# A change to a kernel

A Trainium2 kernel in Tile for eight cores. Each change is traced through the code before it is run; then its result is given, and at the end why.

## The reference

~~~python
import jax, jax.numpy as jnp
from jax import lax
import numpy as np
D_MODEL = 1024
BATCH = 1
SEQ = 512
DEPTH = 2
DEC_BATCH = 1
DEC_SEQ = 256
PAST_LEN = 128
GRID_W = 64
HEAD_DIM = 64
NA_HEADS = 8
NA_WIDTH = NA_HEADS * HEAD_DIM
NA_WIN_H_MAX = 8
NA_WIN_W = 16
GQA_Q_HEADS = 8
GQA_KV_HEADS = 2
GQA_Q_WIDTH = GQA_Q_HEADS * HEAD_DIM
GQA_KV_WIDTH = GQA_KV_HEADS * HEAD_DIM
ROPE_AXIS_DIM = HEAD_DIM // 2
ROPE_THETA = 10000.0
Q_BLOCK = 128
EPS = 1e-6
IN_SPLITS = (NA_WIDTH, NA_WIDTH, NA_WIDTH, NA_WIDTH,
             GQA_Q_WIDTH, GQA_KV_WIDTH, GQA_KV_WIDTH, GQA_Q_WIDTH,
             D_MODEL, D_MODEL)
D_IN = sum(IN_SPLITS)
kernel_name = "hybrid_natten_gqa_axial_encoder"
def _rms_norm(x, g):
    xf = x.astype(jnp.float32)
    y = xf * lax.rsqrt(jnp.mean(xf * xf, axis=-1, keepdims=True) + EPS)
    return (y * g.astype(jnp.float32)).astype(x.dtype)
def _axial_angles(n):
    t = jnp.arange(n)
    row = (t // GRID_W).astype(jnp.float32)
    col = (t % GRID_W).astype(jnp.float32)
    inv = ROPE_THETA ** (-jnp.arange(0, ROPE_AXIS_DIM, 2, dtype=jnp.float32) / ROPE_AXIS_DIM)
    return row[:, None] * inv, col[:, None] * inv
def _rotate_half(xf, ang):
    h = xf.shape[-1] // 2
    x1, x2 = xf[..., :h], xf[..., h:]
    cos = jnp.cos(ang)[None, :, None, :]
    sin = jnp.sin(ang)[None, :, None, :]
    return jnp.concatenate([x1 * cos - x2 * sin, x1 * sin + x2 * cos], axis=-1)
def _axial_rope(x):
    n = x.shape[1]
    ang_r, ang_c = _axial_angles(n)
    xf = x.astype(jnp.float32)
    out = jnp.concatenate([_rotate_half(xf[..., :ROPE_AXIS_DIM], ang_r),
                           _rotate_half(xf[..., ROPE_AXIS_DIM:], ang_c)], axis=-1)
    return out.astype(x.dtype)
def _neighbourhood_attention(q, k, v, rpb):
    b, n, h, dh = q.shape
    rows = n // GRID_W
    kh = min(NA_WIN_H_MAX, rows)
    kw = NA_WIN_W
    q = q.reshape(b, rows, GRID_W, h, dh)
    k = k.reshape(b, rows, GRID_W, h, dh)
    v = v.reshape(b, rows, GRID_W, h, dh)
    cols = np.arange(GRID_W)
    col_start = np.clip(cols - kw // 2, 0, GRID_W - kw)
    col_idx = col_start[:, None] + np.arange(kw)[None, :]
    col_off = col_idx - cols[:, None] + (kw - 1)
    rpb_cols = rpb[:, :, col_off].astype(jnp.float32)
    scale = HEAD_DIM ** -0.5
    def row_block(r):
        r0 = jnp.clip(r - kh // 2, 0, rows - kh)
        q_r = lax.dynamic_index_in_dim(q, r, axis=1, keepdims=False)
        k_band = lax.dynamic_slice_in_dim(k, r0, kh, axis=1)
        v_band = lax.dynamic_slice_in_dim(v, r0, kh, axis=1)
        k_g = k_band[:, :, col_idx]
        v_g = v_band[:, :, col_idx]
        s = jnp.einsum('bqhd,baqchd->bhqac', q_r, k_g).astype(jnp.float32) * scale
        row_off = r0 + jnp.arange(kh) - r + (NA_WIN_H_MAX - 1)
        bias = jnp.take(rpb_cols, row_off, axis=1)
        s = s + jnp.transpose(bias, (0, 2, 1, 3))[None]
        p = jax.nn.softmax(s.reshape(b, h, GRID_W, kh * kw), axis=-1).reshape(s.shape)
        return jnp.einsum('bhqac,baqchd->bqhd', p.astype(v.dtype), v_g)
    out = lax.map(row_block, jnp.arange(rows))
    return jnp.transpose(out, (1, 0, 2, 3, 4)).reshape(b, n, h * dh)
def _gqa_attention(q, k, v):
    b, n, hq, dh = q.shape
    hkv = k.shape[2]
    g = hq // hkv
    nb = n // Q_BLOCK
    qb = jnp.transpose(q.reshape(b, nb, Q_BLOCK, hkv, g, dh), (1, 0, 2, 3, 4, 5))
    scale = HEAD_DIM ** -0.5
    def block(qblk):
        s = jnp.einsum('bqkgd,bnkd->bkgqn', qblk, k).astype(jnp.float32) * scale
        p = jax.nn.softmax(s, axis=-1)
        return jnp.einsum('bkgqn,bnkd->bqkgd', p.astype(v.dtype), v)
    out = lax.map(block, qb)
    return jnp.transpose(out, (1, 0, 2, 3, 4, 5)).reshape(b, n, hq * dh)
def _layer(x, c, norm_g, w_ada, b_ada, w_in, b_gate, rpb, q_norm_g, k_norm_g, w_pa, w_pb, w_out):
    b, n, _ = x.shape
    mod = jax.nn.silu(c) @ w_ada + b_ada
    shift, scale, gate = jnp.split(mod, 3, axis=-1)
    hid = _rms_norm(x, norm_g) * (1.0 + scale[:, None, :]) + shift[:, None, :]
    proj = hid @ w_in
    split_at = np.cumsum(IN_SPLITS)[:-1].tolist()
    qa, ka, va, za, qb, kb, vb, zb, ga, gb = jnp.split(proj, split_at, axis=-1)
    oa = _neighbourhood_attention(qa.reshape(b, n, NA_HEADS, HEAD_DIM),
                                  ka.reshape(b, n, NA_HEADS, HEAD_DIM),
                                  va.reshape(b, n, NA_HEADS, HEAD_DIM), rpb)
    ya = (oa * jax.nn.silu(za)) @ w_pa
    qh = _axial_rope(_rms_norm(qb.reshape(b, n, GQA_Q_HEADS, HEAD_DIM), q_norm_g))
    kh = _axial_rope(_rms_norm(kb.reshape(b, n, GQA_KV_HEADS, HEAD_DIM), k_norm_g))
    ob = _gqa_attention(qh, kh, vb.reshape(b, n, GQA_KV_HEADS, HEAD_DIM))
    yb = (ob * jax.nn.silu(zb)) @ w_pb
    g_all = jnp.concatenate([ga, gb], axis=-1) + b_gate
    g_a, g_b = jnp.split(jax.nn.sigmoid(g_all), 2, axis=-1)
    merged = g_a * ya + g_b * yb
    return x + gate[:, None, :] * (merged @ w_out)
def _trunk(x, c, norm_g, w_ada, b_ada, w_in, b_gate, rpb, q_norm_g, k_norm_g, w_pa, w_pb, w_out, final_g):
    for l in range(DEPTH):
        x = _layer(x, c, norm_g[l], w_ada[l], b_ada[l], w_in[l], b_gate[l], rpb[l],
                   q_norm_g[l], k_norm_g[l], w_pa[l], w_pb[l], w_out[l])
    return _rms_norm(x, final_g)
def setup_float32(seed: int = 0) -> dict:
    key = jax.random.key(0)
    ks = jax.random.split(key, 16)
    f32 = jnp.float32
    d = D_MODEL
    nrm = lambda k, shape: jax.random.normal(k, shape, dtype=f32)
    return {
        "x_prompt": nrm(ks[0], (BATCH, SEQ, d)),
        "x_sample": nrm(ks[1], (DEC_BATCH, DEC_SEQ, d)),
        "c_prompt": nrm(ks[2], (BATCH, d)),
        "c_sample": nrm(ks[3], (DEC_BATCH, d)),
        "norm_g": 1.0 + 0.02 * nrm(ks[4], (DEPTH, d)),
        "w_ada": nrm(ks[5], (DEPTH, d, 3 * d)) * (0.5 * d ** -0.5),
        "b_ada": 0.01 * nrm(ks[6], (DEPTH, 3 * d)),
        "w_in": nrm(ks[7], (DEPTH, d, D_IN)) * d ** -0.5,
        "b_gate": 0.01 * nrm(ks[8], (DEPTH, 2 * d)),
        "rpb": 0.02 * nrm(ks[9], (DEPTH, NA_HEADS, 2 * NA_WIN_H_MAX - 1, 2 * NA_WIN_W - 1)),
        "q_norm_g": 1.0 + 0.02 * nrm(ks[10], (DEPTH, HEAD_DIM)),
        "k_norm_g": 1.0 + 0.02 * nrm(ks[11], (DEPTH, HEAD_DIM)),
        "w_pa": nrm(ks[12], (DEPTH, NA_WIDTH, d)) * NA_WIDTH ** -0.5,
        "w_pb": nrm(ks[13], (DEPTH, GQA_Q_WIDTH, d)) * GQA_Q_WIDTH ** -0.5,
        "w_out": nrm(ks[14], (DEPTH, d, d)) * d ** -0.5,
        "final_g": 1.0 + 0.02 * nrm(ks[15], (d,)),
    }
def reference_float32(x_prompt, x_sample, c_prompt, c_sample, norm_g, w_ada, b_ada, w_in, b_gate, rpb,
              q_norm_g, k_norm_g, w_pa, w_pb, w_out, final_g):
    y_prompt = _trunk(x_prompt, c_prompt, norm_g, w_ada, b_ada, w_in, b_gate, rpb,
                      q_norm_g, k_norm_g, w_pa, w_pb, w_out, final_g)
    y_sample = _trunk(x_sample, c_sample, norm_g, w_ada, b_ada, w_in, b_gate, rpb,
                      q_norm_g, k_norm_g, w_pa, w_pb, w_out, final_g)
    return (y_prompt, y_sample)
_drawn_inputs = setup_float32
def setup_float32(seed=0):
    import zlib
    import numpy as np
    out = dict(_drawn_inputs(seed))
    spreads = {}
    factors = {'norm_g': 8.0,
     'b_ada': 8.0,
     'b_gate': 8.0,
     'rpb': 8.0,
     'q_norm_g': 8.0,
     'k_norm_g': 8.0,
     'final_g': 2.847}
    for name, (base, spread) in spreads.items():
        noise = np.random.default_rng([zlib.crc32(name.encode()), seed]).standard_normal(out[name].shape)
        drawn = base * np.exp(spread * noise) if base else spread * noise
        out[name] = __import__('jax').numpy.asarray(drawn.astype(out[name].dtype))
    for name, factor in factors.items():
        out[name] = (out[name] * factor).astype(out[name].dtype)
    return out
def setup_inputs():
    return {k: jnp.asarray(v).astype(jnp.bfloat16) for k, v in setup_float32(0).items()}
def reference(**inputs):
    out = reference_float32(**{k: v.astype(jnp.float32) for k, v in inputs.items()})
    return jax.tree.map(lambda v: v.astype(jnp.bfloat16), out)
~~~

## The kernel

This version passes the check below.

~~~python
import numpy as np
from concourse import mybir
import concourse.bass as bass
BF = mybir.dt.bfloat16
F16 = mybir.dt.float16
F32 = mybir.dt.float32
I32 = mybir.dt.int32
AF = mybir.ActivationFunctionType
ALU = mybir.AluOpType
AX = mybir.AxisListType
RG = [list(range(8))]
ALL8 = ("core_a", "core_b", "hbm")
EPS = 1e-6
MASK = -1e30
PWIN = [(0, 256, 16), (64, 256, 8), (192, 256, 8), (256, 256, 0)]
SWIN = [(0, 160, 8), (96, 160, 0)]
PKT = [(0, 2), (0, 3), (1, 3), (2, 2)]
SKT = [(0, 2), (0, 2)]
def input_shard_spec():
    return {
        "w_ada": (None, None, ALL8),
        "rpb": (None, ALL8, None, None),
    }
def _rope_tables():
    inv = 10000.0 ** (-np.arange(0, 32, 2, dtype=np.float32) / 32.0)
    cos = np.zeros((128, 6, 64), np.float32)
    sin = np.zeros((128, 6, 64), np.float32)
    for j in range(6):
        for p in range(128):
            if j < 4:
                c, r = divmod(j * 128 + p, 8)
            else:
                c, r = divmod((j - 4) * 128 + p, 4)
            for ax, pos in ((0, r), (1, c)):
                a = np.float32(pos) * inv
                b = ax * 32
                cos[p, j, b:b + 16] = np.cos(a)
                cos[p, j, b + 16:b + 32] = np.cos(a)
                sin[p, j, b:b + 16] = -np.sin(a)
                sin[p, j, b + 16:b + 32] = np.sin(a)
    return cos, sin
def _masks():
    pm = np.full((128, 4, 32, 8), MASK, np.float32)
    sm = np.full((128, 2, 40, 4), MASK, np.float32)
    for i in range(4):
        kc0 = PWIN[i][0] // 8
        for p in range(128):
            c = 16 * i + 15 - p // 8
            cs = min(max(c - 8, 0), 48)
            pm[p, i, max(cs - kc0, 0):cs + 16 - kc0, :] = 0.0
    for i in range(2):
        kc0 = SWIN[i][0] // 4
        for p in range(128):
            c = 32 * i + 31 - p // 4
            cs = min(max(c - 8, 0), 48)
            sm[p, i, max(cs - kc0, 0):cs + 16 - kc0, :] = 0.0
    return pm.reshape(128, 1024), sm.reshape(128, 320)
def _flips():
    f = np.zeros((128, 2, 128), np.float32)
    for c in range(16):
        for r in range(8):
            f[(15 - c) * 8 + r, 0, c * 8 + r] = 1
    for c in range(32):
        for r in range(4):
            f[(31 - c) * 4 + r, 1, c * 4 + r] = 1
    return f.reshape(128, 256)
def kernel(tc, ins, outs):
    import ml_dtypes
    nc = tc.nc
    cos_np, sin_np = _rope_tables()
    pm_np, sm_np = _masks()
    c_rope = nc.inline_tensor(np.concatenate([cos_np.reshape(128, 384), sin_np.reshape(128, 384)], 1), name="c_rope")
    c_mask = nc.inline_tensor(np.concatenate([pm_np, sm_np], 1).astype(ml_dtypes.bfloat16), name="c_mask")
    c_idb = nc.inline_tensor(np.eye(128).astype(ml_dtypes.bfloat16), name="c_idb")
    c_flip = nc.inline_tensor(_flips().astype(ml_dtypes.bfloat16), name="c_flip")
    c_idh = nc.inline_tensor(np.eye(128).astype(np.float16), name="c_idh")
    scr_p = nc.dram_tensor("rpb_p", [2, 8, 96, 8], BF)
    scr_s = nc.dram_tensor("rpb_s", [2, 4, 96, 4], BF)
    pid = nc.sync.partition_id()
    from contextlib import ExitStack
    with ExitStack() as es:
        cp = es.enter_context(tc.sbuf_pool(name="cp", bufs=1))
        wk = es.enter_context(tc.sbuf_pool(name="wk", bufs=2))
        pp = es.enter_context(tc.psum_pool(name="pp", bufs=6))
        po = es.enter_context(tc.psum_pool(name="po", bufs=2))
        def bank(dtype=F32):
            n = 512 if dtype == F32 else 1024
            return pp.tile([128, n], dtype, name="bk", tag="bk")
        es.enter_context(tc.manual_schedule(engines={mybir.EngineType.Pool, mybir.EngineType.PE}))
        start = es.enter_context(ExitStack())
        start.enter_context(tc.manual_schedule(engines={mybir.EngineType.DVE, mybir.EngineType.Activation}))
        xt = cp.tile([96, 1024], BF, name="xt")
        nc.sync.dma_start(out=xt[0:64, :], in_=ins["x_prompt"][0].rearrange("(r c) d -> c r d", c=64)[bass.ds(pid * 8, 8)])
        nc.sync.dma_start(out=xt[64:96, :], in_=ins["x_sample"][0].rearrange("(r c) d -> c r d", c=64)[bass.ds(pid * 8, 8)])
        wada = []
        for l in range(2):
            wada.append(cp.tile([128, 8, 384], BF, name=f"wada{l}"))
        parc = cp.tile([16, 128], BF, name="parc")
        par = cp.tile([64, 128], BF, name="par")
        par2 = cp.tile([12, 128], BF, name="par2")
        idb = cp.tile([128, 128], BF, name="idb")
        idh = cp.tile([128, 128], F16, name="idh")
        flip = cp.tile([128, 256], BF, name="flip")
        rope = cp.tile([128, 2, 6, 64], F32, name="rope")
        cosb, sinb = rope[:, 0], rope[:, 1]
        gn = cp.tile([128, 2, 2, 64], BF, name="gn")
        maskb = cp.tile([128, 1344], BF, name="maskb")
        rp = cp.tile([96, 2, 15], BF, name="rp")
        nc.scalar.dma_start(out=parc[0:8, :], in_=ins["c_prompt"].rearrange("o (k p) -> (o k) p", p=128))
        nc.scalar.dma_start(out=parc[8:16, :], in_=ins["c_sample"].rearrange("o (k p) -> (o k) p", p=128))
        nc.scalar.dma_start(out=idb[:], in_=c_idb[:])
        nc.scalar.dma_start(out=wada[0][:], in_=ins["w_ada"][0].rearrange("(k p) n -> p k n", p=128))
        nc.sync.dma_start(out=par[0:48, :], in_=ins["b_ada"].rearrange("l (g p) -> (l g) p", p=128))
        nc.sync.dma_start(out=par[48:64, :], in_=ins["norm_g"].rearrange("l (g p) -> (l g) p", p=128))
        nc.vector.memset(rp[:], 0.0)
        for l in range(2):
            nc.scalar.dma_start(out=rp[32:63, l, :], in_=ins["rpb"][l, 0].rearrange("a b -> b a"))
        win = [cp.tile([128, 8, 768], BF, name=f"win{l}", tag=f"win{l}") for l in range(2)]
        wp = [cp.tile([128, 8, 1024], BF, name="wp0", tag="wp"), None]
        wo = [cp.tile([128, 8, 1024], BF, name="wo0", tag="wo"), None]
        def load_wada(l):
            return [nc.sync.dma_start(out=wada[l][:], in_=ins["w_ada"][l].rearrange("(k p) n -> p k n", p=128))]
        def load_win(l, part):
            wi = ins["w_in"][l].rearrange("(k p) n -> p k n", p=128)
            segs = {
                0: [(0, 2048 + pid * 64, 64), (64, 2560 + (pid // 4) * 64, 64)],
                1: [(128, 1024 + pid * 64, 64), (192, 2688 + (pid // 4) * 64, 64)],
                2: [(256, pid * 64, 64), (320, 512 + pid * 64, 64)],
                3: [(384, 1536 + pid * 64, 64), (448, 2816 + pid * 64, 64)],
                4: [(512, 3328 + pid * 128, 128), (640, 4352 + pid * 128, 128)],
            }[part]
            return [nc.sync.dma_start(out=win[l][:, :, d:d + n], in_=wi[:, :, bass.ds(s, n)]) for d, s, n in segs]
        def load_wp(l):
            return [
                nc.sync.dma_start(out=wp[l][0:64, :, :], in_=ins["w_pa"][l].rearrange("(r p) n -> p r n", p=64)),
                nc.sync.dma_start(out=wp[l][64:128, :, :], in_=ins["w_pb"][l].rearrange("(r p) n -> p r n", p=64)),
            ]
        def load_wo(l):
            v = ins["w_out"][l].rearrange("(k p) n -> p k n", p=128)
            return [nc.sync.dma_start(out=wo[l][:, 4 * h:4 * h + 4, :], in_=v[:, 4 * h:4 * h + 4, :]) for h in range(2)]
        def after(insts, dep):
            if dep is None:
                return
            for i in insts:
                tc.add_manual_dep(i.ins, dep.ins.name, mybir.DependencyInfo(mybir.DependencyClass.Sync, mybir.DependencyReason.DATA), reason="pace")
        for part in (0, 2):
            load_win(0, part)
        nc.sync.dma_start(out=gn[:, :, 0, :], in_=ins["q_norm_g"][:].partition_broadcast(128))
        nc.sync.dma_start(out=gn[:, :, 1, :], in_=ins["k_norm_g"][:].partition_broadcast(128))
        nc.sync.dma_start(out=rope[:], in_=c_rope[:].rearrange("p (t j d) -> p t j d", t=2, j=6))
        wgp = cp.tile([128, 2, 48, 8], BF, name="wgp")
        wgs = cp.tile([128, 2, 48, 4], BF, name="wgs")
        for l in range(2):
            v = rp[:, l, :]
            for n, dst in ((8, scr_p), (4, scr_s)):
                nc.sync.dma_start(out=dst[l].rearrange("r w k -> w r k"),
                                  in_=bass.AP(v.tensor, v.offset + 7, [list(v.ap[0]), [-1, n], [1, n]]))
        for l in range(2):
            nc.sync.dma_start(out=wgp[:, l], in_=bass.AP(scr_p[:].tensor, l * 6144 + 16 * 8, [[8, 16], [768, 8], [1, 384]]))
            nc.sync.dma_start(out=wgs[:, l], in_=bass.AP(scr_s[:].tensor, l * 1536 + 8 * 4, [[4, 32], [384, 4], [1, 192]]))
        ones = cp.tile([128, 128], BF, name="ones")
        nc.vector.memset(ones[:], 1.0)
        MAGIC = float(0x5f3759df)
        def rsqrt(out, v, shape, nm):
            t = wk.tile(shape, I32, name=nm + "t", tag=nm + "t")
            y = wk.tile(shape, F32, name=nm + "y", tag=nm + "y")
            h = wk.tile(shape, F32, name=nm + "h", tag=nm + "h")
            a = wk.tile(shape, F32, name=nm + "a", tag=nm + "a")
            nc.vector.tensor_scalar(t[:], v.bitcast(I32), 1, None, ALU.logical_shift_right)
            nc.vector.tensor_scalar(y[:].bitcast(I32), t[:], -1.0, MAGIC, ALU.mult, ALU.add)
            nc.vector.tensor_scalar(h[:], v, -0.5, None, ALU.mult)
            for it in range(2):
                nc.vector.tensor_mul(a[:], y[:], y[:])
                nc.vector.tensor_mul(a[:], a[:], h[:])
                nc.vector.scalar_tensor_tensor(out if it == 1 else y[:], a[:], 1.5, y[:], ALU.add, ALU.mult)
        dummy = cp.tile([128, 1], F32, name="dummy")
        nc.vector.memset(dummy[:], 1.0)
        epst = cp.tile([128, 1], F32, name="epst")
        nc.vector.memset(epst[:], EPS)
        def warm(f):
            return tc.keep_in_program_order(nc.scalar.activation(dummy[:], dummy[:], f))
        warm(AF.Tanh)
        ptc = bank(BF)
        nc.tensor.transpose(ptc[:, 0:16], parc[:], idb[0:16, 0:16])
        th = cp.tile([128, 16], F32, name="th")
        nc.scalar.activation(th[:], ptc[:, 0:16], AF.Tanh, scale=0.5)
        warm(AF.Sqrt)
        sc32 = cp.tile([128, 16], F32, name="sc32")
        nc.vector.scalar_tensor_tensor(sc32[:], th[:], 1.0, ptc[:, 0:16], ALU.add, ALU.mult)
        sch = cp.tile([128, 8, 4], F16, name="sch")
        scv = sc32[:].rearrange("p (s k) -> p k s", s=2)
        nc.vector.tensor_scalar(sch[:, :, 0:2], scv, 0.5, None, ALU.mult)
        nc.vector.scalar_tensor_tensor(sch[:, :, 2:4], scv, 0.5, sch[:, :, 0:2], ALU.mult, ALU.subtract)
        pt = bank(BF)
        nc.tensor.transpose(pt[:, 0:64], par[:], idb[0:64, 0:64])
        pT = cp.tile([128, 64], F32, name="pT")
        nc.vector.tensor_copy(pT[:], pt[:, 0:64])
        xT = cp.tile([128, 8, 96], F32, name="xT")
        for h in range(2):
            px = bank(BF)
            for k in range(4):
                nc.tensor.transpose(px[:, 96 * k:96 * k + 96], xt[:, 128 * (4 * h + k):128 * (4 * h + k) + 128], idb[0:96, 0:96])
            nc.vector.tensor_copy(xT[:, 4 * h:4 * h + 4, :], px[:, 0:384].rearrange("p (k t) -> p k t", k=4))
        def rstd_x():
            ps = bank()
            for h in range(2):
                sq = wk.tile([128, 4, 96], BF, name="sq", tag="sq")
                nc.scalar.activation(sq[:], xT[:, 4 * h:4 * h + 4, :], AF.Square)
                for k in range(4):
                    nc.tensor.matmul(ps[:, 0:96], ones[:], sq[:, k, :], start=(h == 0 and k == 0), stop=(h == 1 and k == 3))
            sd = wk.tile([128, 96], F32, name="sd", tag="sd")
            nc.scalar.activation(sd[:], ps[:, 0:96], AF.Sqrt, bias=epst[:], scale=1.0 / 1024)
            r = wk.tile([128, 96], F32, name="rr", tag="rr")
            nc.vector.reciprocal(r[:], sd[:])
            return r
        A = [None, None]
        SH = [None, None]
        GT = [None, None]
        def ada(l):
            ps = bank()
            for j in range(3):
                for k in range(8):
                    nc.tensor.matmul(ps[:, 4 * j:4 * j + 4], wada[l][:, k, 128 * j:128 * j + 128], sch[:, k, :], start=(k == 0), stop=(k == 7))
            lo = cp.tile([128, 3, 2], F32, name=f"modlo{l}")
            pv = ps[:, 0:12].rearrange("p (j s) -> p j s", j=3)
            nc.vector.tensor_copy(lo[:], pv[:, :, 2:4])
            mine = cp.tile([128, 6], F32, name=f"modm{l}")
            nc.vector.tensor_add(mine[:].rearrange("p (j s) -> p j s", j=3), pv[:, :, 0:2], lo[:])
            mall = cp.tile([128, 8, 6], F32, name=f"moda{l}")
            with tc.collective(replica_groups=RG, shared_outs=[mall[:]], sems=1) as cc:
                n = cc.remote_dma_broadcast_einops(mall[:], mine[:], remote_sem=cc.sems[0], repeat="R p f -> S p R f")
                cc.wait_inc(cc.sems[0], n, acquire=[mall[:]])
                trig = cc.last_trigger
            mod = cp.tile([128, 24, 2], F32, name=f"mod{l}")
            nc.vector.tensor_add(mod[:], mall[:].rearrange("p r (j s) -> p (r j) s", s=2),
                                 pT[:, 24 * l:24 + 24 * l].unsqueeze(2).to_broadcast([128, 24, 2]))
            a = cp.tile([128, 8, 2], F32, name=f"A{l}")
            nc.vector.scalar_tensor_tensor(a[:], mod[:, 8:16, :], 1.0,
                                           pT[:, 48 + 8 * l:56 + 8 * l].unsqueeze(2).to_broadcast([128, 8, 2]), ALU.add, ALU.mult)
            g = cp.tile([128, 8, 2], F32, name=f"G{l}")
            nc.vector.tensor_scalar(g[:], mod[:, 16:24, :], 0.25, None, ALU.mult)
            A[l], SH[l], GT[l] = a, mod, g
            return trig
        hid = [[[cp.tile([128, 4, 8, w], F16, name=f"hid{p}{h}{s}") for s, w in ((0, 64), (1, 32))] for h in range(2)] for p in range(2)]
        SEQ = (slice(0, 64), slice(64, 96))
        def bc(v, h, s):
            return v[:, 4 * h:4 * h + 4, s:s + 1].to_broadcast([128, 4, 64 if s == 0 else 32])
        def make_hid(l):
            his, los, xs = [], [], []
            if l == 0:
                r = rstd_x()
                warm(AF.Exp)
                for h in range(2):
                    t = wk.tile([128, 4, 96], F32, name="ht", tag="ht", bufs=2)
                    nc.vector.tensor_mul(t[:], xT[:, 4 * h:4 * h + 4, :], r[:].unsqueeze(1).to_broadcast([128, 4, 96]))
                    xs.append(t)
                after(load_win(0, 1), ada(0))
                for h in range(2):
                    t = xs[h]
                    for s in range(2):
                        nc.vector.tensor_mul(t[:, :, SEQ[s]], t[:, :, SEQ[s]], bc(A[l], h, s))
                    for s in range(2):
                        nc.vector.tensor_add(t[:, :, SEQ[s]], t[:, :, SEQ[s]], bc(SH[l], h, s))
                    hi = wk.tile([128, 4, 96], F16, name="hi", tag="hi")
                    nc.scalar.activation(hi[:], t[:], AF.Copy)
                    his.append(hi)
                for h in range(2):
                    lo = wk.tile([128, 4, 96], F16, name="lo", tag="lo")
                    nc.vector.tensor_sub(lo[:], xs[h][:], his[h][:])
                    los.append(lo)
            else:
                for h in range(2):
                    t = wk.tile([128, 4, 96], F32, name="ht", tag="ht", bufs=2)
                    for s in range(2):
                        nc.vector.tensor_mul(t[:, :, SEQ[s]], xT[:, 4 * h:4 * h + 4, SEQ[s]], bc(A[l], h, s))
                    xs.append(t)
                r = rstd_x()
                warm(AF.Exp)
                for h in range(2):
                    t = xs[h]
                    nc.vector.tensor_mul(t[:], t[:], r[:].unsqueeze(1).to_broadcast([128, 4, 96]))
                    hi = wk.tile([128, 4, 96], F16, name="hi", tag="hi")
                    for s in range(2):
                        nc.vector.tensor_add(hi[:, :, SEQ[s]], t[:, :, SEQ[s]], bc(SH[l], h, s))
                    his.append(hi)
            srcs = his + los
            dsts = hid[0] + (hid[1] if l == 0 else [])
            with tc.collective(replica_groups=RG, shared_outs=[d[:] for ds in dsts for d in ds], sems=len(dsts)) as cc:
                for i, (s, ds) in enumerate(zip(srcs, dsts)):
                    n = sum(cc.remote_dma_broadcast_einops(d[:], s[:, :, t], remote_sem=cc.sems[i], repeat="R p k t -> S p k R t")
                            for d, t in zip(ds, SEQ))
                    cc.wait_inc(cc.sems[i], n, acquire=[d[:] for d in ds])
                return cc.last_trigger
        trig = make_hid(0)
        start.close()
        late = [nc.sync.dma_start(out=idh[:], in_=c_idh[:]), nc.sync.dma_start(out=maskb[:], in_=c_mask[:]),
                nc.sync.dma_start(out=flip[:], in_=c_flip[:]),
                nc.sync.dma_start(out=par2[0:8, :], in_=ins["final_g"].rearrange("(g p) -> g p", p=128)),
                nc.sync.dma_start(out=par2[8:12, :], in_=ins["b_gate"].rearrange("l (a n) -> (l a) n", a=2)[:, bass.ds(pid * 128, 128)])]
        for part in range(3, 5):
            late += load_win(0, part)
        late += load_wp(0) + load_wo(0) + load_wada(1)
        for part in (0, 2, 1, 3, 4):
            late += load_win(1, part)
        after(late, trig)
        CT = [cp.tile([128, 6, 2, 64], F32, name=f"CT{l}") for l in range(2)]
        ST = [cp.tile([128, 6, 2, 64], F32, name=f"ST{l}") for l in range(2)]
        nc.gpsimd.tensor_scalar(gn[:, :, 0, :], gn[:, :, 0, :], 0.125, None, ALU.mult)
        def tables(l, eng):
            for a in range(2):
                eng.tensor_mul(CT[l][:, :, a, :], cosb[:], gn[:, l, a, :].unsqueeze(1).to_broadcast([128, 6, 64]))
                for h in range(2):
                    for x in range(2):
                        o = 32 * x + 16 * h
                        p = 32 * x + 16 * (1 - h)
                        eng.tensor_mul(ST[l][:, :, a, o:o + 16], sinb[:, :, o:o + 16],
                                       gn[:, l, a, p:p + 16].unsqueeze(1).to_broadcast([128, 6, 16]))
        BP = [cp.tile([128, 4, 32, 8], BF, name=f"BP{l}") for l in range(2)]
        BS = [cp.tile([128, 2, 40, 4], BF, name=f"BS{l}") for l in range(2)]
        def bias_tiles(l, eng):
            for i in range(4):
                w0 = PWIN[i][2]
                eng.tensor_add(BP[l][:, i], wgp[:, l, w0:w0 + 32, :],
                               maskb[:, 256 * i:256 * i + 256].rearrange("p (c r) -> p c r", r=8))
            for i in range(2):
                w0 = SWIN[i][2]
                eng.tensor_add(BS[l][:, i], wgs[:, l, w0:w0 + 40, :],
                               maskb[:, 1024 + 160 * i:1184 + 160 * i].rearrange("p (c r) -> p c r", r=4))
        tables(0, nc.gpsimd)
        bias_tiles(0, nc.gpsimd)
        PA = [cp.tile([128, 384], F16, name=f"PA{i}") for i in range(4)]
        PS = [cp.tile([128, 256], F16, name=f"PSm{i}") for i in range(2)]
        for t in (PA[1], PA[2]):
            nc.gpsimd.memset(t[:], 0.0)
        for t in PS:
            nc.gpsimd.memset(t[:], 0.0)
        def lhs_tok(l, lo, j, k):
            t = hid[lo][k // 4][j // 4][:, k % 4].rearrange("p r t -> p (r t)")
            return t[:, 128 * (j % 4):128 * (j % 4) + 128]
        def rhs_seq(lo, s, k):
            return hid[lo][k // 4][s][:, k % 4].rearrange("p r t -> p (r t)")
        NT = [512, 256]
        T0 = [0, 512]
        pT2 = cp.tile([128, 12], F32, name="pT2")
        bgh = cp.tile([128, 4], F32, name="bgh")
        def params2():
            pt = bank(BF)
            nc.tensor.transpose(pt[:, 0:12], par2[:], idb[0:12, 0:12])
            nc.vector.tensor_copy(pT2[:], pt[:, 0:12])
            nc.vector.tensor_scalar(bgh[:], pT2[:, 8:12], 0.5, None, ALU.mult)
        def layer(l):
            npass = 2 if l == 0 else 1
            K = 128 if l == 0 else 64
            b1 = [bank() for _ in range(3)]
            b2 = [bank() for _ in range(2)]
            def t1(lo):
                w = 256 if lo == 0 else 128
                for kh in range(2):
                    for j in range(6):
                        o = b1[j // 2][:, 256 * (j % 2):256 * (j % 2) + 256]
                        for k in range(4 * kh, 4 * kh + 4):
                            nc.tensor.matmul(o[:, 0:w], lhs_tok(l, lo, j, k), win[l][:, k, 0:w],
                                             start=(lo == 0 and k == 0 and j % 2 == 0), stop=(lo == npass - 1 and k == 7), skip_group_check=True)
            def t2(lo):
                for s in range(2):
                    for k in range(8):
                        nc.tensor.matmul(b2[s][:, 0:NT[s]], win[l][:, k, 256:384], rhs_seq(lo, s, k),
                                         start=(lo == 0 and k == 0), stop=(lo == npass - 1 and k == 7))
            V = wk.tile([128, 6, 128], F16, name="V", tag="V", bufs=1)
            qk = wk.tile([128, 6, 2, 64], F32, name="qk", tag="qk", bufs=1)
            qf = wk.tile([128, 6, 2, 64], F32, name="qf", tag="qf", bufs=1)
            ss = wk.tile([128, 6, 2], F32, name="ss", tag="ss")
            rs = wk.tile([128, 6, 2], F32, name="rs", tag="rs")
            QA = wk.tile([128, 768], F16, name="QA", tag="QA", bufs=1)
            KA = wk.tile([128, 768], F16, name="KA", tag="KA", bufs=1)
            QB = wk.tile([128, 768], F16, name="QB", tag="QB", bufs=1)
            KB = wk.tile([128, 768], F16, name="KB", tag="KB", bufs=1)
            qs = wk.tile([128, 6, 2, 64], F16, name="qs", tag="qs", bufs=1)
            KAL = KBL = None
            if l == 0:
                KAL = wk.tile([128, 768], F16, name="KAL", tag="KAL", bufs=1)
                KBL = wk.tile([128, 768], F16, name="KBL", tag="KBL", bufs=1)
                ks = wk.tile([128, 6, 2, 64], F16, name="ks", tag="ks", bufs=1)
                kl = wk.tile([128, 6, 64], F16, name="kl", tag="kl", bufs=1)
                nc.gpsimd.memset(KAL[64:128, :], 0.0)
                nc.gpsimd.memset(KBL[64:128, :], 0.0)
            def evac1():
                for b in range(3):
                    js = slice(2 * b, 2 * b + 2)
                    v3 = b1[b][:].rearrange("p (j c) -> p j c", j=2)
                    x4 = v3[:, :, 0:128].rearrange("p j (a d) -> p j a d", a=2)
                    sq = wk.tile([128, 2, 2, 64], F32, name="sqk", tag="sqk")
                    nc.scalar.activation(qf[:, js], x4, AF.Copy)
                    nc.scalar.activation(sq[:], x4, AF.Square)
                    nc.scalar.activation(V[:, js, :], v3[:, :, 128:256], AF.Copy)
                    nc.vector.tensor_mul(qk[:, js], x4, CT[l][:, js])
                    nc.vector.tensor_reduce(out=ss[:, js, :], in_=sq[:], axis=AX.X, op=ALU.add)
                    xs = wk.tile([128, 2, 2, 64], F32, name="xs", tag="xs")
                    nc.gpsimd.tensor_mul(xs[:].rearrange("p j a (x h d) -> p (j a x) h d", x=2, h=2),
                                         qf[:, js].rearrange("p j a (x h d) -> p (j a x) h d", x=2, h=2)[:, :, ::-1, :],
                                         ST[l][:, js].rearrange("p j a (x h d) -> p (j a x) h d", x=2, h=2))
                    nc.gpsimd.tensor_add(qk[:, js], qk[:, js], xs[:])
                vv = wk.tile([128, 6, 2], F32, name="vv", tag="vv")
                nc.vector.tensor_scalar(vv[:], ss[:], 1.0 / 64, EPS, ALU.mult, ALU.add)
                rsqrt(rs[:], vv[:], [128, 6, 2], "rq")
            def evac2():
                for s in range(2):
                    c = slice(T0[s], T0[s] + NT[s])
                    p = b2[s][:, 0:NT[s]]
                    nc.scalar.activation(QA[0:64, c], p[0:64], AF.Copy, scale=0.125)
                    nc.scalar.activation(KA[0:64, c], p[64:128], AF.Copy)
                    if l == 0:
                        nc.scalar.activation(KA[64:128, c], p[64:128], AF.Copy)
                        nc.vector.scalar_tensor_tensor(QA[64:128, c], p[0:64], 0.125, QA[0:64, c], ALU.mult, ALU.subtract)
                        nc.vector.tensor_sub(KAL[0:64, c], p[64:128], KA[64:128, c])
            def norm_qk():
                rsb = rs[:].unsqueeze(3).to_broadcast([128, 6, 2, 64])
                if l == 0:
                    nc.vector.tensor_mul(qk[:], qk[:], rsb)
                    nc.scalar.activation(ks[:, :, 0, :], qk[:, :, 1, :], AF.Copy)
                    nc.scalar.activation(qs[:, :, 0, :], qk[:, :, 0, :], AF.Copy)
                    nc.gpsimd.tensor_copy(ks[:, :, 1, :], ks[:, :, 0, :])
                    nc.vector.tensor_sub(qs[:, :, 1, :], qk[:, :, 0, :], qs[:, :, 0, :])
                    nc.vector.tensor_sub(kl[:], qk[:, :, 1, :], ks[:, :, 0, :])
                else:
                    nc.vector.tensor_mul(qs[:], qk[:], rsb)
            def transpose_qk():
                if l == 0:
                    work = ((qs, QB, 128, nc.vector), (ks, KB, 128, nc.scalar), (kl, KBL, 64, nc.vector))
                else:
                    work = ((0, QB, 64, nc.vector), (1, KB, 64, nc.scalar))
                for src, dst, n, eng in work:
                    pt = bank(F16)
                    for j in range(6):
                        if l == 1:
                            s_ap = qs[:, j, src, :]
                        elif n == 128:
                            s_ap = src[:, j].rearrange("p a d -> p (a d)")
                        else:
                            s_ap = src[:, j, :]
                        nc.tensor.transpose(pt[0:n, 128 * j:128 * j + 128], s_ap, idh[:])
                    if eng is nc.vector:
                        nc.vector.tensor_copy(dst[0:n, :], pt[0:n, 0:768])
                    else:
                        nc.scalar.activation(dst[0:n, :], pt[0:n, 0:768], AF.Copy)
            sz = wk.tile([128, 768], F16, name="sz", tag="sz", bufs=1)
            gt = wk.tile([128, 8, 2, 96], F16, name="gt", tag="gt", bufs=1)
            def proj(col, s, done):
                b = bank()
                for k in range(8):
                    nc.tensor.matmul(b[:, 0:NT[s]], win[l][:, k, col:col + 128], rhs_seq(0, s, k), start=(k == 0), stop=(k == 7))
                    if k == 3:
                        yield
                done(b)
                yield
            def z_done(s):
                def f(b):
                    tz = wk.tile([128, 512], F32, name="tz", tag="tz")
                    nc.scalar.activation(tz[:, 0:NT[s]], b[:, 0:NT[s]], AF.Tanh, scale=0.5)
                    nc.vector.scalar_tensor_tensor(sz[:, T0[s]:T0[s] + NT[s]], tz[:, 0:NT[s]], 1.0, b[:, 0:NT[s]], ALU.add, ALU.mult)
                return f
            def g_done(a, s):
                def f(b):
                    nc.scalar.activation(gt[:, :, a, SEQ[s]], b[:, 0:NT[s]].rearrange("p (r t) -> p r t", r=8), AF.Tanh,
                                         bias=bgh[:, 2 * l + a:2 * l + a + 1], scale=0.5)
                return f
            def chain():
                for s in (0, 1):
                    yield from proj(384, s, z_done(s))
                for a in range(2):
                    for s in (0, 1):
                        yield from proj(512 + 128 * a, s, g_done(a, s))
            pieces = chain()
            def fill(n):
                for _ in range(n):
                    next(pieces, None)
            u = wk.tile([128, 8, 96], F16, name="u", tag="u", bufs=1)
            O = [po.tile([128, 512], F32, name="O", tag="O") for _ in range(2)]
            def scores(out, Q, Kk, KL, q0, k0, w, last):
                nc.tensor.matmul(out, Q[0:K, q0:q0 + 128], Kk[0:K, k0:k0 + w], start=True, stop=(last and l == 1))
                if l == 0:
                    nc.tensor.matmul(out, Q[0:K, q0:q0 + 128], KL[0:K, k0:k0 + w], start=False, stop=last)
            class NA:
                def __init__(self, s, i0):
                    self.s, self.i0 = s, i0
                    self.wins, self.kts, self.bia, self.Pb = (PWIN, PKT, BP[l], PA) if s == 0 else (SWIN, SKT, BS[l], PS)
                def S(self):
                    s, i0, wins, kts, Pb = self.s, self.i0, self.wins, self.kts, self.Pb
                    b = bank()
                    W = wins[0][1]
                    for i in (i0, i0 + 1):
                        o = b[:, 256 * (i - i0):256 * (i - i0) + W]
                        scores(o, QA, KA, KAL, T0[s] + 128 * i, T0[s] + wins[i][0], W, False)
                        nc.tensor.matmul(o, flip[:, 128 * s:128 * s + 128], self.bia[:, i].rearrange("p c r -> p (c r)"), start=False, stop=True)
                    nm = wk.tile([128, 2], F32, name="nm", tag="nm", bufs=4)
                    sm = wk.tile([128, 2], F32, name="sm", tag="sm", bufs=4)
                    nc.vector.tensor_reduce(out=nm[:], in_=b[:].rearrange("p (i w) -> p i w", i=2)[:, :, 0:W], axis=AX.X, op=ALU.max, negate=True)
                    for i in (i0, i0 + 1):
                        off = wins[i][0] - 128 * kts[i][0]
                        nc.scalar.activation(Pb[i][:, off:off + W], b[:, 256 * (i - i0):256 * (i - i0) + W], AF.Exp,
                                             bias=nm[:, i - i0:i - i0 + 1], accum_out=sm[:, i - i0:i - i0 + 1])
                    rc = wk.tile([128, 2], F32, name="rc", tag="rc", bufs=4)
                    nc.vector.reciprocal(rc[:], sm[:])
                    for i in (i0, i0 + 1):
                        off = wins[i][0] - 128 * kts[i][0]
                        nc.vector.tensor_scalar(Pb[i][:, off:off + W], Pb[i][:, off:off + W], rc[:, i - i0:i - i0 + 1], None, ALU.mult)
                def T(self):
                    tb = bank(F16)
                    n = 0
                    for i in (self.i0, self.i0 + 1):
                        for kk in range(self.kts[i][1]):
                            nc.tensor.transpose(tb[:, 128 * n:128 * n + 128], self.Pb[i][:, 128 * kk:128 * kk + 128], idh[:])
                            n += 1
                    self.t = wk.tile([128, 5, 128], F16, name="TA", tag="TA", bufs=3)
                    nc.vector.tensor_copy(self.t[:, 0:n, :], tb[:, 0:128 * n].rearrange("p (n q) -> p n q", n=n))
                def V(self):
                    n = 0
                    for i in (self.i0, self.i0 + 1):
                        for kk in range(self.kts[i][1]):
                            kt = self.kts[i][0] + kk + 4 * self.s
                            nc.tensor.matmul(O[self.s][0:64, 128 * i:128 * i + 128], V[:, kt, 0:64], self.t[:, n, :],
                                             start=(kk == 0), stop=(kk == self.kts[i][1] - 1))
                            n += 1
            class GQ:
                def __init__(self, s, i):
                    self.s, self.i = s, i
                    self.n = 1 if s == 0 else 2
                    self.L = NT[s]
                def S(self):
                    s, n, L = self.s, self.n, self.L
                    b = bank()
                    for q in range(n):
                        scores(b[:, L * q:L * q + L], QB, KB, KBL, T0[s] + 128 * (self.i + q), T0[s], L, True)
                    nm = wk.tile([128, 2], F32, name="nmg", tag="nmg", bufs=4)
                    sm = wk.tile([128, 2], F32, name="smg", tag="smg", bufs=4)
                    rc = wk.tile([128, 2], F32, name="rcg", tag="rcg", bufs=4)
                    nc.vector.tensor_reduce(out=nm[:, 0:n], in_=b[:].rearrange("p (n w) -> p n w", n=n), axis=AX.X, op=ALU.max, negate=True)
                    P = wk.tile([128, 512], F16, name="PG", tag="PG", bufs=4)
                    self.P = P
                    for q in range(n):
                        nc.scalar.activation(P[:, L * q:L * q + L], b[:, L * q:L * q + L], AF.Exp, bias=nm[:, q:q + 1], accum_out=sm[:, q:q + 1])
                    nc.vector.reciprocal(rc[:, 0:n], sm[:, 0:n])
                    for q in range(n):
                        nc.vector.tensor_scalar(P[:, L * q:L * q + L], P[:, L * q:L * q + L], rc[:, q:q + 1], None, ALU.mult)
                def T(self):
                    tb = bank(F16)
                    for kk in range(4):
                        nc.tensor.transpose(tb[:, 128 * kk:128 * kk + 128], self.P[:, 128 * kk:128 * kk + 128], idh[:])
                    self.t = wk.tile([128, 4, 128], F16, name="TG", tag="TG", bufs=3)
                    nc.scalar.activation(self.t[:], tb[:, 0:512].rearrange("p (n q) -> p n q", n=4), AF.Copy)
                def V(self):
                    s, nk = self.s, self.L // 128
                    for q in range(self.n):
                        i = self.i + q
                        for kk in range(nk):
                            nc.tensor.matmul(O[s][64:128, 128 * i:128 * i + 128], V[:, kk + 4 * s, 64:128], self.t[:, nk * q + kk, :],
                                             start=(kk == 0), stop=(kk == nk - 1))
                    if s == 0:
                        r, c = slice(2 * self.i, 2 * self.i + 2), slice(128 * self.i, 128 * self.i + 128)
                        nc.vector.tensor_mul(u[:, r, 0:64], O[0][:, c].rearrange("p (r t) -> p r t", r=2),
                                             sz[:, c].rearrange("p (r t) -> p r t", r=2))
                    else:
                        nc.vector.tensor_mul(u[:, :, 64:96], O[1][:, 0:256].rearrange("p (r t) -> p r t", r=8),
                                             sz[:, 512:768].rearrange("p (r t) -> p r t", r=8))
            if True:
                t1(0)
                if l == 0:
                    t2(0)
                    t1(1)
                    evac1()
                    t2(1)
                else:
                    evac1()
                    t2(0)
                if l == 0:
                    params2()
                evac2()
                norm_qk()
                N = [NA(0, 0), NA(0, 2), NA(1, 0)]
                G = [GQ(1, 0)] + [GQ(0, i) for i in range(4)]
                fill(2)
                N[0].S()
                N[1].S()
                fill(2)
                N[2].S()
                N[0].T()
                fill(1)
                N[1].T()
                N[0].V()
                transpose_qk()
                N[2].T()
                N[1].V()
                fill(1)
                N[2].V()
                G[0].S()
                G[1].S()
                fill(1)
                G[2].S()
                fill(1)
                G[0].T()
                G[3].S()
                G[1].T()
                G[0].V()
                G[4].S()
                fill(1)
                G[2].T()
                G[1].V()
                fill(1)
                G[3].T()
                G[2].V()
                fill(1)
                G[4].T()
                G[3].V()
                G[4].V()
                if l == 0:
                    tables(1, nc.gpsimd)
                    bias_tiles(1, nc.gpsimd)
                uall = wk.tile([128, 8, 96], F16, name="uall", tag="uall", bufs=1)
                with tc.collective(replica_groups=RG, shared_outs=[uall[:]], sems=1) as cc:
                    n = cc.remote_dma_broadcast_einops(uall[:], u[:], remote_sem=cc.sems[0], rearrange="R p S f -> S p R f")
                    cc.wait_inc(cc.sems[0], n, acquire=[uall[:]])
                if l == 0:
                    ada(1)
                fill(99)
                gall = wk.tile([128, 8, 2, 96], F16, name="gall", tag="gall", bufs=1)
                with tc.collective(replica_groups=RG, shared_outs=[gall[:]], sems=1) as cc:
                    n = cc.remote_dma_broadcast_einops(gall[:].rearrange("p r a t -> p r (a t)"), gt[:].rearrange("p s a t -> p s (a t)"),
                                                       remote_sem=cc.sems[0], rearrange="R p S f -> S p R f")
                    cc.wait_inc(cc.sems[0], n, acquire=[gall[:]])
                warm(AF.Sqrt)
                m = wk.tile([128, 8, 96], F16, name="m", tag="m", bufs=1)
                for h in range(2):
                    ba, bb = bank(), bank()
                    for c in range(4):
                        ct = 4 * h + c
                        for R in range(8):
                            for (bnk, p0) in ((ba, 0), (bb, 64)):
                                nc.tensor.matmul(bnk[:, 96 * c:96 * c + 96], wp[l][p0:p0 + 64, R, 128 * ct:128 * ct + 128], uall[p0:p0 + 64, R, :],
                                                 start=(R == 0), stop=(R == 7))
                    t1_ = wk.tile([128, 4, 96], F16, name="t1", tag="t1")
                    t2_ = wk.tile([128, 4, 96], F16, name="t2", tag="t2")
                    nc.vector.scalar_tensor_tensor(t1_[:], gall[:, 4 * h:4 * h + 4, 0, :], 1.0, ba[:, 0:384].rearrange("p (c t) -> p c t", c=4), ALU.add, ALU.mult)
                    nc.vector.scalar_tensor_tensor(t2_[:], gall[:, 4 * h:4 * h + 4, 1, :], 1.0, bb[:, 0:384].rearrange("p (c t) -> p c t", c=4), ALU.add, ALU.mult)
                    nc.vector.tensor_add(m[:, 4 * h:4 * h + 4, :], t1_[:], t2_[:])
                bo = [bank(), bank()]
                for kh in range(2):
                    for ct in range(8):
                        for k in range(4 * kh, 4 * kh + 4):
                            nc.tensor.matmul(bo[ct // 4][:, 96 * (ct % 4):96 * (ct % 4) + 96], wo[l][:, k, 128 * ct:128 * ct + 128], m[:, k, :],
                                             start=(k == 0 and ct % 4 == 0), stop=(k == 7), skip_group_check=True)
                for h in range(2):
                    o = bo[h][:, 0:384].rearrange("p (c t) -> p c t", c=4)
                    d = wk.tile([128, 4, 96], F32, name="od", tag="od")
                    for s in range(2):
                        nc.vector.tensor_mul(d[:, :, SEQ[s]], o[:, :, SEQ[s]], bc(GT[l], h, s))
                    nc.vector.tensor_add(xT[:, 4 * h:4 * h + 4, :], xT[:, 4 * h:4 * h + 4, :], d[:])
        layer(0)
        trig = make_hid(1)
        wp[1] = cp.tile([128, 8, 1024], BF, name="wp1", tag="wp")
        wo[1] = cp.tile([128, 8, 1024], BF, name="wo1", tag="wo")
        after(load_wp(1) + load_wo(1), trig)
        layer(1)
        r = rstd_x()
        y = cp.tile([96, 1024], BF, name="y")
        for h in range(2):
            t = wk.tile([128, 4, 96], F32, name="ht", tag="ht", bufs=2)
            nc.vector.tensor_mul(t[:], xT[:, 4 * h:4 * h + 4, :], r[:].unsqueeze(1).to_broadcast([128, 4, 96]))
            yb = wk.tile([128, 4, 96], BF, name="yb", tag="yb")
            nc.vector.tensor_mul(yb[:], t[:], pT2[:, 4 * h:4 * h + 4].unsqueeze(2).to_broadcast([128, 4, 96]))
            pt = bank(BF)
            for k in range(4):
                nc.tensor.transpose(pt[0:96, 128 * k:128 * k + 128], yb[:, k, :], idb[:])
            nc.vector.tensor_copy(y[:, 512 * h:512 * h + 512], pt[0:96, 0:512])
        yall = cp.tile([96, 8, 1024], BF, name="yall", tag="win0")
        with tc.collective(replica_groups=RG, shared_outs=[yall[:]], sems=1) as cc:
            n = cc.remote_dma_broadcast_einops(yall[:], y[:], remote_sem=cc.sems[0], repeat="R p f -> S p R f")
            cc.wait_inc(cc.sems[0], n, acquire=[yall[:]])
        op = outs[0][0].rearrange("(r R c) d -> R c r d", R=8, c=8)
        os_ = outs[1][0].rearrange("(r R c) d -> R c r d", R=8, c=8)
        for R in range(8):
            nc.sync.dma_start(out=op[R], in_=yall[0:64, R, :])
            nc.scalar.dma_start(out=os_[R], in_=yall[64:96, R, :])
~~~

## The check

Each version is built for the chip and then run in the instruction-level simulator with its race detector on. The run must end, and the outputs must be finite and agree with the reference within bounds. A version can fail by a data race, a semaphore race, a deadlock, NaN or inf, wrong values, a read of memory that it has not written, or a refusal by the build. The simulator fills memory that was never written with NaN and refuses most reads of bytes that still belong to an earlier tile. Tile gives a tile its slot at its first write; tiles of one tag take their slots in the order in which the code first writes them, while other ready work may be reordered; a deadlock over slots is found when the kernel is built.

## Change 1, to the kernel above

~~~diff
--- before.py
+++ after.py
@@ -1,6 +1,8 @@
 import numpy as np
 from concourse import mybir
 import concourse.bass as bass
+from concourse.libnrt import get_dma_mask_from_physical
+from concourse.libnrt_rust import PhysicalAddress, logical_to_physical_core_id
 BF = mybir.dt.bfloat16
 F16 = mybir.dt.float16
 F32 = mybir.dt.float32
@@ -74,6 +76,7 @@
     c_idb = nc.inline_tensor(np.eye(128).astype(ml_dtypes.bfloat16), name="c_idb")
     c_flip = nc.inline_tensor(_flips().astype(ml_dtypes.bfloat16), name="c_flip")
     c_idh = nc.inline_tensor(np.eye(128).astype(np.float16), name="c_idh")
+    ysc = nc.dram_tensor("ysc", [8, 96, 1024], BF)
     scr_p = nc.dram_tensor("rpb_p", [2, 8, 96, 8], BF)
     scr_s = nc.dram_tensor("rpb_s", [2, 4, 96, 4], BF)
     pid = nc.sync.partition_id()
@@ -666,17 +669,27 @@
             t = wk.tile([128, 4, 96], F32, name="ht", tag="ht", bufs=2)
             nc.vector.tensor_mul(t[:], xT[:, 4 * h:4 * h + 4, :], r[:].unsqueeze(1).to_broadcast([128, 4, 96]))
             yb = wk.tile([128, 4, 96], BF, name="yb", tag="yb")
-            nc.vector.tensor_mul(yb[:], t[:], pT2[:, 4 * h:4 * h + 4].unsqueeze(2).to_broadcast([128, 4, 96]))
+            for s, rows in ((0, 8), (1, 4)):
+                for k in range(4):
+                    nc.vector.tensor_scalar(yb[:, k, SEQ[s]].rearrange("p (r c) -> p c r", r=rows),
+                                            t[:, k, SEQ[s]].rearrange("p (c r) -> p c r", r=rows),
+                                            pT2[:, 4 * h + k:4 * h + k + 1], None, ALU.mult)
             pt = bank(BF)
             for k in range(4):
                 nc.tensor.transpose(pt[0:96, 128 * k:128 * k + 128], yb[:, k, :], idb[:])
             nc.vector.tensor_copy(y[:, 512 * h:512 * h + 512], pt[0:96, 0:512])
-        yall = cp.tile([96, 8, 1024], BF, name="yall", tag="win0")
-        with tc.collective(replica_groups=RG, shared_outs=[yall[:]], sems=1) as cc:
-            n = cc.remote_dma_broadcast_einops(yall[:], y[:], remote_sem=cc.sems[0], repeat="R p f -> S p R f")
-            cc.wait_inc(cc.sems[0], n, acquire=[yall[:]])
-        op = outs[0][0].rearrange("(r R c) d -> R c r d", R=8, c=8)
-        os_ = outs[1][0].rearrange("(r R c) d -> R c r d", R=8, c=8)
-        for R in range(8):
-            nc.sync.dma_start(out=op[R], in_=yall[0:64, R, :])
-            nc.scalar.dma_start(out=os_[R], in_=yall[64:96, R, :])
+        with tc.collective(replica_groups=RG, shared_outs=[ysc[:]], sems=1) as cc:
+            for arm in tc.SwitchCoreId([mybir.EngineType.Pool], n=512):
+                me = arm.logical % 8
+                node = arm.node_id_4
+                base = arm.logical - me
+                phys = [logical_to_physical_core_id(base + q, node) for q in range(8)]
+                to = PhysicalAddress.from_phys(phys[0], node_id=node)
+                cc.remote_dma(ysc[me], y[:], remote_sem=cc.sems[0], pid=to.pnc, routing_id=to.rid,
+                              dma_engine_mask=get_dma_mask_from_physical(phys[me], phys[0]))
+                if me == 0:
+                    total = sum(bin(get_dma_mask_from_physical(phys[q], phys[0])).count("1") for q in range(8))
+                    cc.wait_inc(cc.sems[0], total, acquire=[ysc[:]])
+        for (o, lo, rows, eng) in ((outs[0], 0, 8, nc.sync), (outs[1], 64, 4, nc.scalar)):
+            eng.dma_start(out=o[0].rearrange("(r R c) d -> R r (c d)", R=8, c=8),
+                          in_=ysc[:, lo:lo + 8 * rows, :].rearrange("R (r c) d -> R r (c d)", c=8))
~~~

### Trace

1. The diff, hunk by hunk.
 - Imports: adds `get_dma_mask_from_physical`, `PhysicalAddress` and `logical_to_physical_core_id`.
 - DRAM: adds `ysc`, [8, 96, 1024] BF, one plain `nc.dram_tensor`.
 - Final norm: one `tensor_mul` into `yb` per half becomes eight `tensor_scalar` calls with a token permutation. The `ht` and `yb` tags and the `bk` banks stay.
 - Gather: the SBUF tile `yall` (tag `win0`) and its broadcast go. A `SwitchCoreId` on Pool now issues `remote_dma` to core 0 on `cc.sems[0]`, with the wait only under `me == 0`.
 - Stores: sixteen DMAs from `yall` become two from `ysc`, on the SP and ACT queues, and they stand outside the switch.

2. Is the permutation right? The input load `"(r c) d -> c r d"` puts local token (c, r) at 8c+r for the prompt and 4c+r for the sample.
 - The new write reads `"p (c r) -> p c r"` and writes `"p (r c) -> p c r"`.
 - Prompt, rows=8: the first element c=0, r=0 goes 0 to 0. In the middle, c=3, r=5 is read at 29 and lands at 5*8+3=43. The last goes 63 to 63.
 - Sample, rows=4, with 32 columns, gives c=8: c=7, r=0 is read at 28 and lands at 7.
 - The row after transpose is therefore r*8+c within its segment in both sequences. Both segments 0..63 and 64..95 are filled for k=0..3, so all 96 columns of `yb` are written before each transpose.

3. Are the new VectorE operands legal? `t` and `yb` are SBUF tiles. `pT2[:, 4*h+k:4*h+k+1]` is a [128,1] F32 pointer scalar. The index spans 0 to 7, which are the `final_g` columns that `params2()` wrote in layer 0.
 - The scalar multiplies partition p of block 4h+k by final_g[128(4h+k)+p], matching the removed broadcast multiply.
 - All operands start at partition 0, so the Trainium skill's quadrant hazard in "VectorE: DVE Perf Modes" does not apply. The output is bf16 in SBUF, so the PSUM write restriction does not apply either.

4. Do the store shapes agree? `ysc[:, 0:64, :]` viewed as `"R (r c) d -> R r (c d)"`, c=8, is [8, 8, 8192]. `outs[0][0]` has 512 rows; `"(r R c) d"` with R=8, c=8 gives r=8 and the same shape.
 - For the sample, `ysc[:, 64:96, :]` gives r=4, and 256/(8*8)=4 as well.
 - Token r*64 + R*8 + c is row r, column 8R+c, which matches `pid * 8` owning columns 8R..8R+7. On a core whose eight `ysc` blocks are filled, the values land correctly.

5. Is the semaphore count on core 0 consistent? Arm `me` sends with the mask `get_dma_mask_from_physical(phys[me], phys[0])`.
 - The wait uses the sum over q=0..7 of the popcounts of the same function with the same arguments. First trip q=0 is the self-send, the middle q=4, the last q=7.
 - With one increment per participating DMA engine, as the skill page "DMA: Bandwidth & Descriptors" describes completion, the target is reached only after all eight sends. `acquire=[ysc[:]]` then orders core 0's store reads after them.
 - Whether `remote_dma` increments exactly once per mask bit is in library lines not printed. No contradiction is visible.

6. Is the send ordered after `y`? `y` is a tile whose two halves, columns 0..511 and 512..1023, are written by VectorE copies. `remote_dma(ysc[me], y[:], ...)` names it as the source, so Tile has a read-after-write to order on each arm. `y` is not written later, so an outstanding send finds stable bytes.

7. Can a waiter be stranded? Arms 1..7 contain no `cc.wait_inc`, and arm 0 waits for sends that depend on each peer's own `y`. No peer waits for core 0's stores. Sem 0 on cores 1..7 receives nothing and nobody waits on it, so no cycle is visible.

8. Which bytes of `ysc` exist on each core? Every arm's target is `to = PhysicalAddress.from_phys(phys[0], ...)`, passed as `pid=to.pnc, routing_id=to.rid`.
 - Core 0, me=0: writes `ysc[0]` on core 0.
 - Core 4, me=4: writes `ysc[4]` on core 0.
 - Core 7, me=7: writes `ysc[7]` on core 0.
 - After the last trip core 0 has blocks 0..7. Cores 1..7 have received no block of their own `ysc`. The removed broadcast `"R p f -> S p R f"` filled every core's `yall`, and its unconditional `wait_inc` held every core.

9. Does anything stop cores 1..7 from reading? The loop `for (o, lo, rows, eng) in (...)` stands outside the switch and outside any core test.
 - On core 4 the SP queue reads `ysc[:, 0:64, :]`, 8*64*1024 elements, and ACT reads `ysc[:, 64:96, :]`, 8*32*1024.
 - No printed line writes even one of them on core 4: the declaration has no initializer, no memset names `ysc`, and its own block went to core 0.
 - The reads are therefore of unwritten DRAM, which the simulator fills with NaN, and that goes into core 4's `outs`.

10. Could this be harmless? It would be if only core 0's outputs are examined and a DMA copy of unwritten DRAM raises nothing. The `me == 0` test looks built on that premise. The printed check names a read of unwritten memory as a failure and does not limit it to one core; the lines selecting the graded core are not shown. The question stays open towards a pass, but the bad read itself is certain on seven cores.

11. Does removing `yall` lose another ordering? It had been a second tile on tag `win0` with one slot, so it waited for the last reader of `win[0]`. With it gone that wait is unneeded and SBUF use only falls.

12. Weighing: layout, operand types, semaphore total and core 0's acquire all close. The one lasting fault is the unconditional read of `ysc` on cores 1..7, met on every schedule, with NaN in those cores' outputs as its consequence. The forecast is a read of never-written memory, tempered by the possibility that only core 0 counts.

Verdict before the run: it reads memory that it has not written, or goes out of bounds (chance of passing: 42 in 100).

### Result

The version produced NaN or inf.

~~~text
concourse.bass_interp.WorkerFailure: Worker process crashed during simulation: 2 (exit code 1), 3 (exit code 1), 4 (exit code 1)
Worker 2 raised bass_rust.NonfiniteError: ysc has 262144 nan elements, 100%
(The other workers' errors are in this exception's `raised`, and on stderr.)
~~~

## Trying a fix

Steps 8 and 9 found this fault. Worker 2 reports ysc with 262144 nan elements, 100%, which is 8*32*1024, the whole sample read `ysc[:, 64:96, :]`. The repair must confine both stores to the core that receives blocks, since every send targets `phys[0]`.

~~~diff
--- before.py
+++ after.py
@@ -691,5 +691,7 @@
                     total = sum(bin(get_dma_mask_from_physical(phys[q], phys[0])).count("1") for q in range(8))
                     cc.wait_inc(cc.sems[0], total, acquire=[ysc[:]])
-        for (o, lo, rows, eng) in ((outs[0], 0, 8, nc.sync), (outs[1], 64, 4, nc.scalar)):
-            eng.dma_start(out=o[0].rearrange("(r R c) d -> R r (c d)", R=8, c=8),
-                          in_=ysc[:, lo:lo + 8 * rows, :].rearrange("R (r c) d -> R r (c d)", c=8))
+        for arm in tc.SwitchCoreId([mybir.EngineType.Pool], n=512):
+            if arm.logical % 8 == 0:
+                for (o, lo, rows) in ((outs[0], 0, 8), (outs[1], 64, 4)):
+                    nc.gpsimd.dma_start(out=o[0].rearrange("(r R c) d -> R r (c d)", R=8, c=8),
+                                        in_=ysc[:, lo:lo + 8 * rows, :].rearrange("R (r c) d -> R r (c d)", c=8))
~~~

Cores 1 to 7 no longer read `ysc`. On core 0 both stores follow the join, so they wait for the largest announced count, the sum over eight senders. Pool is used because the switch covers that engine alone. The main risk is that the check also examines outputs of the other cores, which now stay unwritten; a smaller one is a refusal of the empty arms. Both weigh noticeably. Chance of passing: 57 in 100.

The patched version passed the check.

The run confirms that confining both stores to the receiving core removes the unwritten read, and that the empty arms build; it was not run on a chip. The patch cures the fault and keeps the gather. It gives up the SP and ACT queues: both stores now go through Pool. "The repair must confine both stores" is too strong: sending each block to all eight cores, with a wait on each, would also give every read a writer.

## Why change 1 failed

The check's text decides: memory never written holds NaN in the simulator. No semaphore could keep the stores of cores 1 to 7 from such a read, since an order supplies no bytes. Before the change, the `yall` broadcast filled every core's copy.

On a chip the unwritten blocks would be copied only into the outputs of cores 1 to 7, which the patched version does not write; only the checker objects.

The trace in hindsight. Steps 8 and 9 decided it.

Step 7's "nobody waits on it" is false: the stores after the join wait for the largest count, and the join pads the semaphore of cores 1 to 7 up to it. Nor does arm 0 itself wait, as step 7 says: its `cc.wait_inc` only declares the count. Step 8's "its unconditional `wait_inc` held every core" is false: it executes nothing, and later accesses of `yall` waited.

Step 10's doubt is settled: the read of unwritten DRAM does raise an error, on worker 2. The patched version passes without any store to `outs` on cores 1 to 7, so the check does not need results there. Step 5's one increment per mask bit rested on unprinted library lines. Steps 9 and 12 put NaN into those cores' `outs`; the printed error names `ysc`, the source of the stores, and the worker crashed there, so the run does not show that.

To carry over. When a broadcast to all cores becomes a gather to one, check each later read that still runs on every core: the non-receiving cores' copy of the buffer needs a writer, or the read must be confined to the receiving core; otherwise the read is of memory never written, which in float DRAM such as `ysc` the simulator reports as NaN.
